# A change to a kernel

A Trainium2 kernel in raw Bass. Each change is traced through the code before it is run; then its result is given, and at the end why.

## The inputs

From the reference program:

~~~python
D_MODEL = 1024
BATCH = 1
SEQ = 128
DEPTH = 2
DEC_BATCH = 1
DEC_SEQ = 512
PAST_LEN = 128
GRID_W = 64
CHUNK = 128
N_EVEN = (DEPTH + 1) // 2
N_ODD = DEPTH // 2
N_SUB = 3
D_FF = 2816
EPS = 1e-6
ROPE_THETA = 10000.0
A_GROUPS = 4
A_DIM = 128
A_WIDTH = A_GROUPS * A_DIM
B_HEADS = 8
B_KV = 2
HEAD_DIM = 64
B_WIDTH = B_HEADS * HEAD_DIM
IN_EVEN = 2 * A_WIDTH + B_WIDTH + 2 * B_KV * HEAD_DIM
MIX_EVEN = A_WIDTH + B_WIDTH
EVEN_SPLITS = (A_WIDTH, 2 * A_WIDTH, 2 * A_WIDTH + B_WIDTH, 2 * A_WIDTH + B_WIDTH + B_KV * HEAD_DIM)
C_HEADS = 4
C_DK = 128
C_DV = 128
C_WIDTH = C_HEADS * C_DV
N_DIR = 2
N_GATES = N_DIR * 2 * C_HEADS
D_GROUPS = 4
D_DIM = 128
D_WIDTH = D_GROUPS * D_DIM
IN_ODD = 2 * C_HEADS * C_DK + 2 * C_WIDTH + N_GATES + D_WIDTH
MIX_ODD = C_WIDTH + D_WIDTH
ODD_SPLITS = (C_HEADS * C_DK, 2 * C_HEADS * C_DK, 2 * C_HEADS * C_DK + C_WIDTH,
              2 * C_HEADS * C_DK + 2 * C_WIDTH, 2 * C_HEADS * C_DK + 2 * C_WIDTH + N_GATES)
~~~

The reference program's inputs, by name, type and shape:

~~~text
x_prompt: float32 [1, 128, 1024]
x_sample: float32 [1, 512, 1024]
c: float32 [1, 1024]
cache_k: float32 [1, 1, 128, 2, 64]
cache_v: float32 [1, 1, 128, 2, 64]
state_C: float32 [1, 1, 2, 4, 128, 128]
state_n: float32 [1, 1, 2, 4, 128]
state_m: float32 [1, 1, 2, 4]
c_ctx: float32 [1024]
norm_gain: float32 [2, 3, 1024]
w_mod: float32 [2, 1024, 9216]
b_mod: float32 [2, 9216]
ffn_w_in: float32 [2, 2, 1024, 5632]
ffn_w_out: float32 [2, 2, 2816, 1024]
w_in_even: float32 [1, 1024, 1792]
w_out_even: float32 [1, 1024, 1024]
spatial_w: float32 [1, 4, 128, 128]
spatial_b: float32 [1, 4, 128]
sgu_gain: float32 [1, 4, 128]
q_gain: float32 [1, 64]
k_gain: float32 [1, 64]
w_in_odd: float32 [1, 1024, 2576]
b_gate_odd: float32 [1, 2, 2, 4]
w_out_odd: float32 [1, 1024, 1024]
~~~

## The kernel

This version passes the check below. Parts that the changes do not touch are left out, as marked.

~~~python
import concourse.bass as bass
from concourse import mybir
from contextlib import ExitStack
import numpy as np
F32 = mybir.dt.float32
F32R = mybir.dt.float32r
ALU = mybir.AluOpType
ACT = mybir.ActivationFunctionType
AX = mybir.AxisListType
P = 128
D = 1024
KT = D // P
T_CTX = 128
T_LAT = 512
T = T_CTX + T_LAT
TT = T // P
HALF = T // 2
# ... lines 18 to 20 left out
D_GROUPS, D_DIM = 4, 128
A_GROUPS, A_DIM = 4, 128
# ... lines 23 to 30 left out
FFN_UNITS = FT + 2 * KT
MIX_EVEN_UNITS = 12
MIX_ODD_UNITS = 14
EPS = 1e-6
# ... lines 35 to 41 stand in the diff
          3 * FFN_UNITS + MIX_EVEN_UNITS + MIX_ODD_UNITS)
EVEN_AT = FFN_UNITS
ODD_AT = 3 * FFN_UNITS + MIX_EVEN_UNITS
def trunk(nc, a, out, mixers=True):
    with ExitStack() as ctx:
        sems = {}
        def sem(name):
            sems[name] = ctx.enter_context(nc.semaphore(name))
            return sems[name]
        arena = [-(-nc.sbuf_base // 64) * 64]
        def place(name, shape, dtype=F32, at=None):
            size = int(np.prod(shape[1:])) * 4
            if at is None:
                at, arena[0] = arena[0], arena[0] + -(-size // 32) * 32
                assert arena[0] <= nc.sbuf_usable_end, (name, arena[0])
            t = nc.alloc_sbuf_tensor_at(name, shape, dtype, offset=at)
            place.at[name] = at
            return t
        place.at = {}
        x = place("x", [P, KT, T])
        h_hi = place("h_hi", [P, KT, T], F32R)
        h_lo = place("h_lo", [P, KT, T], F32R)
        hid_hi = place("hid_hi", [P, CHUNK_TILES[0], T], F32R)
        hid_lo = place("hid_lo", [P, CHUNK_TILES[0], T], F32R)
# ... lines 66 to 68 left out
        mod_raw = place("mod_raw", [P, KT, MOD_COLS])
        mod_acc = place("mod_acc", [P, 2, MOD_COLS])
# ... lines 71 to 74 left out
        silu_c = place("silu_c", [P, KT, 2])
        rows_t = place("rows_t", [P, 72])
        ident = place("ident", [P, P])
# ... lines 78 to 94 stand in the diff
        rows_kept = sem("rows_kept")
        silu_ready = sem("silu_ready")
        ones_set = sem("ones_set")
        x_in = sem("x_in")
# ... lines 99 to 101 left out
        mod_first_in = [sem(f"mod_first_in{r}") for r in range(MOD_PE_BLOCKS)]
        mod_first_sum = sem("mod_first_sum")
# ... lines 104 to 109 left out
        w_used = sem("w_used")
# ... lines 111 to 115 left out
        out_ready = sem("out_ready")
        x_updated = sem("x_updated")
        squared = sem("squared")
# ... lines 119 to 124 stand in the diff
        dve_chain = sem("dve_chain")
        y_turned = sem("y_turned")
        y_kept_act = sem("y_kept_act")
# ... lines 128 to 131 left out
        q_tok = place("q_tok", [P, TT, NH * HD], at=place.at["hid_hi"] + KT * T * 4)
        v_gate = place("v_gate", [P, TT, A_WIDTH], at=place.at["hid_lo"] + KT * T * 4)
        u_gate = place("u_gate", [P, A_GROUPS, T], at=place.at["work_a"])
        o = place.at["mod_raw"]
# ... lines 136 to 141 left out
        assert 15872 <= KT * MOD_COLS * 4
        spatial_raw = place("spatial_raw", [P, A_GROUPS, P], at=place.at["hid_hi"])
        q_feat = place("q_feat", [P, NH // 2, T], at=place.at["h_hi"])
        k_feat = place("k_feat", [P, NKV, KEY_TILES * P], at=place.at["h_hi"] + 10240)
        PROBS = 4
        prob = place("prob", [P, PROBS, T], at=place.at["h_lo"])
        prob_t = place("prob_t", [P, 2, T], at=place.at["h_lo"] + PROBS * T * 4)
        rot = place("rot", [P, T])
# ... lines 150 to 181 left out
        def turned_out(copy, n, *more):
            if n < 4:
                dst = k_feat[:, :, 2 * (n - 1) * P:2 * n * P].rearrange("p g (t k) -> p t g k", t=2)
                src = bank[n % 4][:, :].rearrange("p (t g k) -> p t g k", t=2, g=2)
            else:
                dst = q_feat[:, :, (n - 4) * P:(n - 3) * P]
                src = bank[n % 4][:, :].rearrange("p (j t) -> p j t", j=4)
            return copy(dst, src, *more)
        def fill_ready(eng, base, r):
            u, t = divmod(r, TT)
            if t == TT - 1:
                eng.wait_ge(w_used, base + u + 1)
# ... lines 194 to 197 left out
        def u_tile_ready(eng, m):
            if m == 0:
                eng.wait_ge(u_gate_ready, 1)
            else:
                eng.wait_ge(w_used, EU + N_TOK_UNITS + m)
# ... lines 203 to 254 left out
        tile_ready = sem("tile_ready")
# ... lines 256 to 287 left out
        SEEN = [sum(g[0] == t for g in GROUPS[:n]) for n, (t, _) in enumerate(GROUPS)]
        STATE_GROUPS = [n for n in range(NG) if n < NG - 2]
        def row_of(t, d, h=0):
            return d * 32 + t * CH + h
        def col_view(tile, d, t):
            return tile[:, row_of(t, d):row_of(t, d) + CH]
        def odd_tile_ready(eng, f):
            unit = (0, 2, 6, 8)[f // 4] + f % 4 // 2
            if f % 2 == 0:
                eng.wait_ge(tile_ready, f // 2 + 1)
            else:
                eng.wait_ge(w_used, OU + unit + 1)
        block = ctx.enter_context(nc.Block())
        class Count:
            def __init__(self, eng, s):
                self.eng, self.s, self.base, self.n = eng, s, 0, 0
            def inc(self, ins):
                self.n += 1
                return ins.then_inc(self.s, 1)
            def wait(self, back=0):
                self.eng.wait_ge(self.s, self.base + (self.n - back))
        A_IN, B_IN = CHUNK_TILES
        A_OUT = A_IN + KT
        assert FFN_UNITS == A_OUT + B_IN + KT
# ... lines 312 to 321 stand in the diff
            return [(0, slice(0, HALF)), (1, slice(HALF, T))]
        norm_at = (0, 2, 3, 5) if mixers else (0, 1, 2, 3)
        norm_kind = (0, 1, 2, 3, 4, 5) if mixers else (0, 2, 3, 5)
# ... lines 325 to 327 left out
        PARTS = ((0, slice(0, T_CTX)), (1, slice(T_CTX, T)))
        PIECES = ((0, 0, slice(0, T_CTX), slice(0, T_CTX)),
                  (0, 1, slice(T_CTX, HALF), slice(T_CTX, HALF)),
                  (1, 1, slice(HALF, T), slice(0, HALF)))
        def scaled(kt):
            return (work_a, work_b)[kt // 2 % 2][:, kt % 2, :]
        def mod_col(v, layer, kind, kt):
            return mod[:, v, bass.ds((layer * 3 * N_SUB + kind) * KT + kt, 1)]
        def raw_view(kind, slot):
            if kind == "mix":
                return w_raw[:, :].rearrange("p (s n c) -> p s n c", s=2, c=P)[:, slot]
            if kind == "one":
                return w_raw[:, :].rearrange("p (s n c) -> p s n c", s=2, c=2 * P)[:, slot, :, 0:P]
            n = {"in": 16, "outA": CHUNK_TILES[0], "outB": CHUNK_TILES[1]}[kind]
            return w_raw[:, :].rearrange("p (n c) -> p n c", c=2 * P)[:, 0:n, slot * P:(slot + 1) * P]
        def split_view(w, kind, slot):
            if kind == "one":
                return w[:, slot].rearrange("p (k c) q -> p k c q", c=2)[:, :, 0, :]
            return w[:, slot, 0:{"in": 16, "mix": 16, "outA": CHUNK_TILES[0], "outB": CHUNK_TILES[1]}[kind], :]
        @block.sync
        def _(sp):
            w_in = a["ffn_w_in"].rearrange("l h (k p) n -> l h p k n", p=P)
            w_out = a["ffn_w_out"].rearrange("l h (k p) n -> l h p k n", p=P)
            w_mod = a["w_mod"].rearrange("l (k p) n -> l p k n", p=P)
            def load_pair(f, kind, pair, which):
                if not (isinstance(pair, int) and pair == 0):
                    sp.wait_ge(lo_ready, 2 * pair)
                l, h = divmod(f, 2)
                if kind == "in":
                    dst = w_raw[:, :].rearrange("p (k g c) -> p k g c", k=KT, g=2)
                    for g in range(2):
                        sp.dma_start(dst[:, :, g, :], w_in[l, h][:, :, bass.ts(which + g * (FT // 2), 2 * P)])\
                            .then_inc(raw_in, 16)
                else:
                    k0, n = (0, A_IN) if kind == "outA" else (A_IN, B_IN)
                    dst = w_raw[:, :].rearrange("p (k c) -> p k c", c=2 * P)
                    for i in range(2):
                        ks = slice(i * n // 2, (i + 1) * n // 2)
# ... lines 366 to 374 stand in the diff
            def ffn(f):
                U = FFN_AT[f] // 2
                def run(in_phase, first, last, kind, origin):
                    with sp.Fori(0, (last - first) // 2) as t:
                        load_pair(f, kind, U + first // 2 + t, t + (first - origin[0]) // 2 + origin[1])
                        if in_phase in MOD_PHASES[f]:
                            load_mod(t + MOD_PHASES[f][in_phase] + 1, (f + 1) // 2)
# ... lines 382 to 387 left out
                if f == 0:
                    load_mod(L1_BLOCK - 1, 0)
                run(3, B_OUT + 2, FFN_UNITS, "outB", (B_OUT, 0))
            def load_mix(unit, w, kts, cols):
                if unit % 2 == 0:
                    sp.wait_ge(lo_ready, unit)
                dst = w_raw[:, unit % 2 * 16 * P:(unit % 2 + 1) * 16 * P].rearrange("p (k c) -> p k c", c=2 * P)
                sp.dma_start(dst[:, 0:kts, 0:cols.stop - cols.start], w[:, :, cols]).then_inc(raw_in, 16)
            def even_sp():
# ... lines 397 to 400 left out
                sp.wait_ge(mod_summed, L1_BLOCK)
# ... lines 402 to 408 left out
                for i, (c0, n) in enumerate(starts):
                    if i == 2:
                        sp.wait_ge(w_used, EU)
# ... lines 412 to 420 left out
            def odd_sp():
# ... lines 422 to 426 left out
                for i, c0 in enumerate((0, 256, K, K + 256, V, V + 256, O, O + 256, DD, DD + 256)):
                    load_mix(OU + i, w, KT, slice(c0, c0 + 256))
                    if i == 1:
                        sp.wait_ge(w_used, OU)
# ... lines 431 to 444 left out
                for i in range(4):
                    load_mix(OU + 10 + i, wo, KT, slice(256 * i, 256 * (i + 1)))
# ... lines 447 to 455 left out
            sp.dma_start(ident[:, :], a["identity"]).then_inc(consts_in, 16)
# ... lines 457 to 459 left out
            sp.dma_start(small_rows[0:KT, 2, :], a["c_ctx"].rearrange("(r p) -> r p", p=P)).then_inc(rows_in, 16)
            sp.dma_start(small_rows[KT:2 * KT, 2, :], a["c"].rearrange("b (r p) -> (b r) p", p=P)).then_inc(rows_in, 16)
            sp.dma_start(small_rows[2 * KT:8 * KT, 2, :], a["norm_gain"].rearrange("l s (r p) -> (l s r) p", p=P))\
# ... lines 463 to 478 stand in the diff
            load_pair(1, "in", FFN_AT[1] // 2, 0)
            load_mod(L1_BLOCK, 1)
            ffn(1)
# ... lines 482 to 487 left out
            for t in range(TT):
                sp.wait_ge(y_kept_act, t + 1)
                sp.wait_ge(y_kept_dve, t + 1)
                dst = out["y_prompt"][0] if t == 0 else out["y_sample"][0][(t - 1) * P:t * P, :]
                sp.dma_start(dst, y_rows[:, t, :]).then_inc(stored, 16)
            sp.wait_ge(stored, 16 * TT)
        @block.tensor
        def _(pe):
# ... lines 496 to 500 left out
            def in_unit(f, s, slot, i, fresh=False):
                n = 22 * f + i
                pe.wait_ge(lo_ready, FFN_AT[f] + s + 1)
                if isinstance(i, int) and i == A_IN:
                    pe.wait_ge(x_updated, out_base(f) + KT)
                elif not (isinstance(i, int) and i == 0):
# ... lines 507 to 509 left out
                for g, kt in order:
                    if (g, kt) == (1, 0) and not (isinstance(i, int) and i in (0, A_IN)):
                        pe.wait_ge(prod_done, n)
                    if fresh and g == 0:
                        pe.wait_ge(h_lo_ready, 8 * norm_at[f] + kt + 1)
                    t = 2 * kt + g
                    ins = split_product(
                        [(bank[2 * g + hf][:, 0:HALF], (slice(None), kt, cols)) for hf, cols in halves()],
                        (w_hi[:, slot, t, :], w_lo[:, slot, t, :]), (h_hi, h_lo), kt == 0, kt == KT - 1)
                    if kt == KT - 1:
                        ins.then_inc(g_ready if g == 0 else w_used, 1)
            def out_unit(f, s, slot, kd, chunk):
                pe.wait_ge(lo_ready, FFN_AT[f] + s + 1)
                first = isinstance(kd, int) and kd == 0
                if first:
                    pe.wait_ge(silu_done, 22 * f + (A_IN, FT)[chunk])
                elif isinstance(kd, int) and kd == 1:
# ... lines 527 to 530 left out
                for k in range(n):
                    if first:
                        pe.wait_ge(hid_lo_done, 22 * f + (0, A_IN)[chunk] + k + 1)
                    ins = split_product(
                        [(bank[2 * slot + hf][:, 0:HALF], (slice(None), k, cols)) for hf, cols in halves()],
                        (w_hi[:, slot, k, :], w_lo[:, slot, k, :]), (hid_hi, hid_lo), k == 0, k == n - 1)
                ins.then_inc(w_used, 1)
            def turn_mod(b):
                pe.wait_ge(mod_summed, b + 1)
                for m in range(MOD_TILES):
                    for v in range(2):
                        ins = pe.matmul(bank[MODB][:, 2 * m + v:2 * m + v + 1], mod_acc[:, v, m * P:(m + 1) * P],
                                        ones[:, 0:1], start=True, stop=True)
# ... lines 544 to 552 stand in the diff
                        if phase in MOD_PHASES[f]:
                            turn_mod(t + MOD_PHASES[f][phase])
                        for slot in range(2):
                            body(first + 2 * t + slot, slot)
                for s in range(2):
                    in_unit(f, s, s, s, fresh=s == 0)
                    if f == 1 and s == 0:
                        turn_mod(L1_BLOCK - 1)
                run(0, 2, A_IN, lambda s, slot: in_unit(f, s, slot, s))
                for s in range(A_IN, A_IN + 2):
                    if f == 2 and s == A_IN:
                        turn_mod(MOD_BLOCKS - 1)
# ... lines 565 to 569 left out
                for s in range(B_OUT, B_OUT + 2):
                    if f == 0 and s == B_OUT:
                        turn_mod(L1_BLOCK - 2)
                    out_unit(f, s, s % 2, s - B_OUT, 1)
                run(3, B_OUT + 2, FFN_UNITS, lambda s, slot: out_unit(f, s, slot, s - B_OUT, 1))
            def out_pair(unit, ready_x, first):
                slot = unit % 2
                pe.wait_ge(lo_ready, unit + 1)
                for i in range(2):
                    if ready_x + i >= first + 2:
                        pe.wait_ge(x_updated, ready_x + i - 1)
                    for k in range(KT):
                        ins = split_product(
                            [(bank[2 * i + hf][:, 0:HALF], (slice(None), k, cols)) for hf, cols in halves()],
                            (w_hi[:, slot, 2 * k + i, :], w_lo[:, slot, 2 * k + i, :]), (hid_hi, hid_lo), k == 0, k == KT - 1)
                    ins.then_inc(out_ready if i == 0 else w_used, 1)
            def token_unit(unit, fill0, fresh, taken):
                slot = unit % 2
                pe.wait_ge(lo_ready, unit + 1)
# ... lines 589 to 592 left out
                for t, kt in order:
# ... lines 594 to 598 left out
                    dst = bank[(fill0 + t) % 4][:, 0:2 * P]
# ... lines 600 to 602 left out
                    if kt == KT - 1:
                        ins.then_inc(tok_ready if t < TT - 1 else w_used, 1)
            def feature_tile(unit, i, banks, last_sem):
                slot = unit % 2
                if i == 0:
                    pe.wait_ge(lo_ready, unit + 1)
                for kt in range(KT):
                    ins = split_product(
                        [(bank[banks + hf][:, 0:HALF], (slice(None), kt, cols)) for hf, cols in halves()],
                        (w_hi[:, slot, 2 * kt + i, :], w_lo[:, slot, 2 * kt + i, :]), (h_hi, h_lo), kt == 0, kt == KT - 1)
                ins.then_inc(last_sem, 1)
            def even_pe():
# ... lines 615 to 666 left out
                def turn_probs(i):
# ... lines 668 to 673 left out
                    for j in range(k1 - k0):
                        ins = pe.transpose(bank[4 + j // 4][:, j % 4 * P:(j % 4 + 1) * P],
                                           prob[:, i % PROBS, j * P:(j + 1) * P], ident[:, :])
# ... lines 677 to 703 left out
            def odd_pe():
                def first_pair(unit):
                    pe.wait_ge(lo_ready, unit + 1)
                    for kt in range(KT):
                        pe.wait_ge(h_lo_ready, KT * 4 + kt + 1)
                        for i in range(2):
                            ins = split_product(
                                [(bank[4 + 2 * i + hf][:, 0:HALF], (slice(None), kt, cols)) for hf, cols in halves()],
                                (w_hi[:, unit % 2, 2 * kt + i, :], w_lo[:, unit % 2, 2 * kt + i, :]), (h_hi, h_lo),
                                kt == 0, kt == KT - 1)
                            if kt == KT - 1:
                                ins.then_inc(tile_ready if i == 0 else w_used, 1)
                def feature_pair(unit, f0):
                    for i in range(2):
                        f = f0 + i
                        if f >= 2:
                            kind, n = (f - 2) // 4, (f - 2) % 4
                            pe.wait_ge(tile_kept_act if kind in (0, 2) else tile_kept_dve, (kind // 2) * 4 + n + 1)
                        feature_tile(unit, i, 4 + 2 * (f % 2), tile_ready if i == 0 else w_used)
                def taken(r):
                    if r < 4:
                        pe.wait_ge(gate_dve, 1 if r < 3 else 3)
                    else:
                        pe.wait_ge(tok_kept_dve, 15 + r - 4 + 1)
                first_pair(OU)
                feature_pair(OU + 1, 2)
                pe.wait_ge(gate_dve, 1)
                for t in range(TT):
                    cols = slice(t * P, (t + 1) * P)
# ... lines 733 to 743 left out
                pe.matmul(bank[3][:, GR:2 * GR], ones[:, :], log_f[:, :], start=True, stop=True).then_inc(gate_pe, 1)
# ... lines 745 to 747 left out
                for i in range(2):
                    ins = pe.transpose(bank[0][0:GR, i * P:(i + 1) * P], ab[:, i, :], ident[:, :])
# ... lines 750 to 752 left out
                pe.matmul(bank[1][:, 0:GR], a_max[:, :], ident[0:GR, 0:GR], start=True, stop=True).then_inc(gate_pe, 1)
                feature_pair(OU + 7, 10)
                pe.wait_ge(gate_dve, 5)
                pe.transpose(bank[2][0:GR, 0:P], m_start[:, :], ident[:, :]).then_inc(gate_pe, 1)
# ... lines 757 to 858 left out
            for r in range(3):
                ins = pe.transpose(bank[5][:, r * P:r * P + 72], small_rows[0:72, r, :], ident[0:72, 0:72])
            ins.then_inc(rows_turned, 1)
            pe.wait_ge(x_in, 32)
            for n in range(2 * TT):
# ... lines 864 to 866 left out
                for q in range(4):
                    kt = 4 * half + q
                    ins = pe.transpose(bank[n % 4][:, q * P:(q + 1) * P], x_rows[:, t, kt * P:(kt + 1) * P], ident[:, :])
                ins.then_inc(x_turned, 1)
            pe.wait_ge(silu_ready, 1)
            for r in range(MOD_PE_BLOCKS):
                pe.wait_ge(mod_first_in[r], 16)
# ... lines 874 to 895 stand in the diff
                t, half = divmod(n, 2)
                if n >= 4:
                    pe.wait_ge(y_kept_act if n % 2 == 0 else y_kept_dve, (n - 4) // 2 + 1)
                for q in range(4):
                    kt = 4 * half + q
                    ins = pe.transpose(bank[n % 4 + 4][:, q * P:(q + 1) * P], x[:, kt, t * P:(t + 1) * P], ident[:, :])
                ins.then_inc(y_turned, 1)
        @block.scalar
        def _(act):
            def split_hi(u, slot, pair, kind):
                act.wait_ge(raw_in, 32 * (pair + 1))
                if not (isinstance(u, int) and u < 2):
                    act.wait_ge(w_used, u - 1)
                act.activation(split_view(w_hi, kind, slot), raw_view(kind, slot), ACT.Copy).then_inc(hi_ready, 1)
            def silu(f, i, c):
                act.wait_ge(g_ready, 22 * f + i + 1)
                for hf, cols in halves():
                    ins = act.activation(work_a[:, c, cols], bank[hf][:, 0:HALF], ACT.Silu)
# ... lines 914 to 917 left out
            def square(n, d, c):
                if not (isinstance(d, int) and d < 2):
                    act.wait_ge(square_added, KT * n + d - 1)
                act.activation(work_a[:, c, :], x[:, d, :], ACT.Square).then_inc(squared, 1)
# ... lines 922 to 932 stand in the diff
                        ins = act.activation(h_hi[:, kt, cols], scaled(kt)[:, cols], ACT.Identity, bias=mod_col(v, l, 3 * j, kt))
                    ins.then_inc(h_hi_ready, 1)
            def ffn(f, after):
# ... lines 936 to 946 left out
                def out_step(kind, origin, final):
                    def body(s, slot, pair):
                        split_hi(U + s, slot, pair, kind)
# ... lines 950 to 993 left out
            def even_act():
# ... lines 995 to 1004 left out
                def roots(n, cols, scale):
                    act.wait_ge(stat_ready, n)
                    act.activation(stat[:, cols], stat[:, cols], ACT.Sqrt, scale=scale, bias=eps[:, 0:1]).then_inc(root_ready, 1)
# ... lines 1008 to 1023 left out
                roots(2, slice(n_qk, n_qk + TT * A_GROUPS), 1.0 / A_DIM)
# ... lines 1025 to 1036 left out
                for i in range(N_ATT + 3):
                    if 2 <= i <= N_ATT + 1:
# ... lines 1039 to 1041 left out
                        act.activation(prob_t[:, (i - 2) % 2, 0:n], bank2[2][:, :, :].rearrange("p a b -> p (a b)")[:, 0:n],
                                       ACT.Copy).then_inc(prob_kept, 1)
                    if i < N_ATT:
# ... lines 1045 to 1049 left out
                        src = bank2[i % 2][:, 0, 0:P] if n == P else bank2[i % 2][:, :, 0:n // 2]
                        dst = prob[:, i % PROBS, 0:n] if n == P else prob[:, i % PROBS, :].rearrange("p (a b) -> p a b", a=2)
                        act.activation(dst, src, ACT.Exp, scale=HD ** -0.5, bias=soft[:, 1, i % 4:i % 4 + 1],
# ... lines 1053 to 1059 left out
                norm(2, EU + MIX_EVEN_UNITS + 1, "in")
            def odd_act():
                def keep(f):
                    odd_tile_ready(act, f)
                    dst, func = (q_f, ACT.Copy) if f < 4 else (o_f, ACT.Sigmoid)
                    for hf, cols in halves():
                        ins = act.activation(dst[:, f % 4, cols], bank[4 + 2 * (f % 2) + hf][:, 0:HALF], func)
                    ins.then_inc(tile_kept_act, 1)
                def split(i):
                    split_hi(OU + i, (OU + i) % 2, (OU + i) // 2, "mix")
                act.wait_ge(gate_w_in, 16)
                act.activation(gate_hi[:, :, :], gate_raw[:, :, :], ACT.Copy).then_inc(gate_w_hi, 1)
                keep(0)
# ... lines 1073 to 1078 left out
                act.activation(gate_abs[:, :, :, :], gate_abs[:, :, :, :], ACT.Exp, scale=-1.0).then_inc(gate_act, 1)
                act.wait_ge(gate_act, 1)
                act.activation(gate_abs[:, :, :, :], gate_abs[:, :, :, :], ACT.Ln, bias=ones[:, 0:1]).then_inc(gate_act, 1)
# ... lines 1082 to 1097 left out
                act.activation(hid_hi[:, 4:8, 0:T_CTX], bank[3][:, :].rearrange("p (g t) -> p g t", g=D_GROUPS), ACT.Copy,
                               scale=(T_CTX * D_DIM) ** -0.5).then_inc(four_hi, 1)
                for g in range(D_GROUPS):
                    act.activation(hid_hi[:, 4 + g, T_CTX:T], bank[4 + g][:, :], ACT.Copy, scale=(T_LAT * D_DIM) ** -0.5)\
                        .then_inc(four_hi, 1)
                for n in range(NG):
# ... lines 1104 to 1112 left out
                    for h in range(CH):
                        r = row_of(t, d, h)
                        act.activation(w_pr[:, c, h, :], bank[0][:, h * P:(h + 1) * P], ACT.Exp, scale=-1.0,
                                       bias=m_start[:, r:r + 1])
                    act.activation(e_m[:, c, :], bank[1][:, :], ACT.Exp, scale=-1.0).then_inc(exps_done, 1)
# ... lines 1118 to 1148 left out
        def _(dve):
            chain = Count(dve, dve_chain)
            def split_lo(u, slot, kind):
                dve.wait_ge(hi_ready, u + 1)
                dve.tensor_tensor(split_view(w_lo, kind, slot), raw_view(kind, slot),
                                  split_view(w_hi, kind, slot).bitcast(F32), ALU.subtract).then_inc(lo_ready, 1)
            def product(f, s, i, c):
                dve.wait_ge(silu_done, 22 * f + i + 1)
                dve.wait_ge(w_used, FFN_AT[f] + s + 1)
# ... lines 1158 to 1165 left out
            def update_x(unit, layer, j, d, c):
                if unit is not None:
                    dve.wait_ge(w_used, unit + 1)
                for hf, v, cols, in_bank in PIECES:
                    xs = x[:, d, cols]
                    ins = dve.scalar_tensor_tensor(out=xs, in0=bank[2 * c + hf][:, in_bank],
                                                   scalar=mod_col(v, layer, 3 * j + 2, d), in1=xs,
                                                   op0=ALU.mult, op1=ALU.add)
                ins.then_inc(x_updated, 1)
            def sum_mod(b, kts):
                if kts[0] == 0:
                    dve.wait_ge(mod_in, 16 * (b + 1))
                for kt in kts:
                    for v in range(2):
                        sc = silu_c[:, kt, v:v + 1]
                        if kt == 0:
                            chain.inc(dve.tensor_scalar(mod_acc[:, v, :], mod_raw[:, kt, :], sc, None, ALU.mult))
                        else:
                            chain.wait(back=1)
                            ins = dve.scalar_tensor_tensor(out=mod_acc[:, v, :], in0=mod_raw[:, kt, :], scalar=sc,
                                                           in1=mod_acc[:, v, :], op0=ALU.mult, op1=ALU.add)
                            if kt == KT - 1 and v == 1:
                                ins.then_inc(mod_summed, 1)
                            else:
                                chain.inc(ins)
            def keep_mod(sums, cols, n):
                for v in range(2):
                    chain.inc(dve.tensor_tensor(keep_mod.tmp(v, n), sums[:, :, v], mod_add[:, cols], ALU.add))
                chain.wait()
                for v in range(2):
                    chain.inc(dve.tensor_tensor(mod[:, v, cols], keep_mod.tmp(v, n), mod_mul[:, cols], ALU.mult))
                chain.wait()
            keep_mod.tmp = lambda v, n: mod_tmp[:, v, 0:n] if n <= MOD_TILES else work_b[:, v, 0:n]
            def keep_block(b):
# ... lines 1200 to 1212 stand in the diff
                        ins = dve.scalar_tensor_tensor(out=h_lo[:, kt, cols], in0=scaled(kt)[:, cols],
                                                       scalar=mod_col(v, l, 3 * j, kt),
                                                       in1=h_hi[:, kt, cols].bitcast(F32), op0=ALU.add, op1=ALU.subtract)
                    ins.then_inc(h_lo_ready, 1)
                for kt in range(KT):
                    if kt >= 4:
# ... lines 1219 to 1229 stand in the diff
                chain.inc(dve.memset(ss[:, :], 0.0))
            def add_sq(n, d, c):
                dve.wait_ge(squared, KT * n + d + 1)
                if isinstance(d, int) and d == 0:
                    chain.wait()
                else:
                    dve.wait_ge(square_added, KT * n + d)
                dve.tensor_tensor(ss[:, :], ss[:, :], work_a[:, c, :], ALU.add).then_inc(square_added, 1)
            def ffn(f, after):
                U, (l, h) = FFN_AT[f], divmod(f, 2)
                def run(phase, first, last, body):
                    turns = (last - first) // 2
                    per = 4 + 2 * KT - 1 if phase in MOD_PHASES[f] else 0
                    start = chain.base + chain.n
                    with dve.Fori(0, turns) as t:
                        chain.base, chain.n = start + t * per, 0
                        for slot in range(2):
                            s = first + 2 * t + slot
                            body(s, slot)
                            if phase in MOD_PHASES[f]:
                                b = t + MOD_PHASES[f][phase]
                                if slot == 0:
                                    sum_mod(b, range(KT // 2, KT))
                                else:
                                    keep_block(b)
                                    sum_mod(b + 1, range(KT // 2))
                        assert chain.n == per, (chain.n, per)
                    chain.base, chain.n = start + turns * per, 0
                def in_step(shift):
                    def body(s, slot):
                        product(f, s - 2, s - 2 + shift[0], slot)
                        split_lo(U + s, slot, "in")
                        hidden_lo(f, s - 2 + shift[0], slot, s - 2 - shift[1])
                    return body
                def out_step(kind, origin, chunk):
# ... lines 1265 to 1271 left out
                def add_in_loop(n, d, c):
                    dve.wait_ge(squared, KT * n + d + 1)
                    dve.wait_ge(square_added, KT * n + d)
                    dve.tensor_tensor(ss[:, :], ss[:, :], work_a[:, c, :], ALU.add).then_inc(square_added, 1)
# ... lines 1276 to 1301 left out
                chain.wait()
# ... lines 1303 to 1311 left out
            def do(ins):
                chain.inc(ins)
                chain.wait()
# ... lines 1315 to 1324 left out
            def even_dve():
# ... lines 1326 to 1404 left out
                for t in range(TT):
                    src = v_gate[:, t, :].rearrange("p (g c) -> p g c", g=A_GROUPS)
                    scale = gate_stat[:, t * A_GROUPS:(t + 1) * A_GROUPS].unsqueeze(2).to_broadcast([P, A_GROUPS, A_DIM])
# ... lines 1408 to 1414 left out
                for g in range(A_GROUPS):
# ... lines 1416 to 1419 left out
                    flat = bank2[g][:, :, :].rearrange("p a b -> p (a b)")[:, 0:T].rearrange("p (t q) -> p t q", q=P)
                    sg = rot[:, :].rearrange("p (t q) -> p t q", q=P)
                    do(dve.scalar_tensor_tensor(out=sg, in0=flat, scalar=rows_t[:, 64 + g:65 + g],
                                                in1=spatial_bias[:, g, :].unsqueeze(1).to_broadcast([P, TT, P]),
                                                op0=ALU.mult, op1=ALU.add))
                    dve.tensor_tensor(u_gate[:, g, :], u_gate[:, g, :], rot[:, :], ALU.mult).then_inc(spatial_gated, 1)
# ... lines 1426 to 1429 left out
                for i in range(N_ATT + 4):
                    if i < N_ATT:
# ... lines 1432 to 1434 left out
                        src = bank2[i % 2][:, 0, 0:P] if n == P else bank2[i % 2][:, :, 0:n // 2]
                        do(dve.tensor_reduce(soft[:, 0, i % 4:i % 4 + 1], src, AX.X if n == P else AX.XY, ALU.max))
                        dve.tensor_scalar(soft[:, 1, i % 4:i % 4 + 1], soft[:, 0, i % 4:i % 4 + 1], -HD ** -0.5, None,
                                          ALU.mult).then_inc(max_ready, 1)
                    if 1 <= i <= N_ATT:
# ... lines 1440 to 1442 left out
                        do(dve.reciprocal(soft[:, 2, c:c + 1], soft[:, 2, c:c + 1]))
                        dve.tensor_scalar(prob[:, (i - 1) % PROBS, 0:n], prob[:, (i - 1) % PROBS, 0:n], soft[:, 2, c:c + 1], None,
                                          ALU.mult).then_inc(prob_ready, 1)
                    if i >= 4 and (i - 4) % NH == NH - 1:
                        t = (i - 4) // NH
                        cols = slice(t * P, (t + 1) * P)
# ... lines 1449 to 1453 left out
            def odd_dve():
                def split(i):
                    split_lo(OU + i, (OU + i) % 2, "mix")
                def keep(f):
                    odd_tile_ready(dve, f)
                    dst, scale = (k_f, DK ** -0.5) if f < 8 else (d_f, 1.0)
                    for hf, cols in halves():
                        ins = dve.tensor_scalar(dst[:, f % 4, cols], bank[4 + 2 * (f % 2) + hf][:, 0:HALF], scale, None, ALU.mult)
                    ins.then_inc(tile_kept_dve, 1)
                def keep_v(r):
                    fill_ready(dve, OU + 4, r)
                    u, t = divmod(r, TT)
                    dve.tensor_copy(v_t[:, t, 2 * P * u:2 * P * (u + 1)], bank[r % 4][:, 0:2 * P]).then_inc(tok_kept_dve, 1)
                gate_v = gates[:, :, :].rearrange("p t (d k h) -> p t d k h", d=2, k=2)
# ... lines 1468 to 1474 left out
                chain.inc(dve.memset(log_f[:, :], 0.0))
                chain.inc(dve.memset(ab[:, :, :], 0.0))
                chain.inc(dve.memset(m_start[:, :], 0.0))
# ... lines 1478 to 1481 left out
                do(dve.tensor_tensor(gates[:, :, :], bank[0][:, 0:16 * TT].rearrange("p (t c) -> p t c", c=16),
                                     gate_bias[:, :].unsqueeze(1).to_broadcast([P, TT, 16]), ALU.add))
                for d in range(2):
                    f = gate_v[:, :, d, 1, :]
                    ins = dve.scalar_tensor_tensor(out=gate_abs[:, :, d, :], in0=f, scalar=-1.0, in1=f, op0=ALU.mult, op1=ALU.max)
# ... lines 1487 to 1499 left out
                for d in range(2):
                    b = bank[3][:, 32 * d:32 * d + TT * CH].rearrange("p (t h) -> p t h", h=CH)
                    chain.inc(dve.tensor_tensor(per_dir(ab[:, 0, :], d), gate_v[:, :, d, 0, :], b, ALU.subtract))
# ... lines 1503 to 1516 left out
                chain.wait()
                chain.inc(dve.tensor_copy(a_max[0:32, :], c_rows[0:32, P - 1:P].to_broadcast([32, P])))
                dve.tensor_copy(a_max[32:GR, :], c_rows[32:GR, 0:1].to_broadcast([32, P])).then_inc(gate_dve, 1)
# ... lines 1520 to 1522 left out
                for d in range(2):
# ... lines 1524 to 1526 left out
                    for t, nxt in [(0, None)] + list(zip(order[:-1], order[1:])):
                        top = gate_abs[:, 0, 0, :]
                        do(dve.tensor_tensor(top, col_view(m_start, d, t), col_view(a_top, d, t), ALU.max))
                        dst = m_end[:, d, :] if nxt is None else col_view(m_start, d, nxt)
# ... lines 1531 to 1595 left out
                def finish(n):
# ... lines 1597 to 1608 left out
                    else:
                        dve.tensor_tensor(hs, den4, num, ALU.mult).then_inc(h_done, 1)
# ... lines 1611 to 1614 left out
                    if t == 0:
                        chain.inc(dve.tensor_copy(c_end[d][:, :, :], bank[6][:, :].rearrange("p (h k) -> p h k", h=CH)))
                        chain.inc(dve.tensor_copy(n_end[:, d, :], bank[7][:, 0:CH]))
                        chain.wait()
                        dve.sem_inc(end_kept, 1)
                        dve.sem_inc(st_taken, 1)
                    else:
                        last = P - 1 if d == 0 else 0
                        for h in range(CH):
                            ins = dve.scalar_tensor_tensor(out=state[:, d, h, :], in0=state[:, d, h, :],
                                                           scalar=w_pr[:, c, h, last:last + 1],
                                                           in1=bank[6 + h // 2][:, h % 2 * 2 * P:(h % 2 + 1) * 2 * P],
                                                           op0=ALU.mult, op1=ALU.add)
# ... lines 1628 to 1635 left out
                for h in range(CH):
                    dve.tensor_tensor(h_sum[:, h, :], h_sum[:, h, :], o_f[:, h, :], ALU.mult).then_inc(h_final, 1)
# ... lines 1638 to 1643 left out
            dve.memset(eps[:, :], EPS)
            dve.memset(ones[:, :], 1.0).then_inc(ones_set, 1)
            chain.inc(dve.memset(mod_mul[:, :], 1.0))
            clear_ss()
            dve.wait_ge(rows_turned, 1)
            for l in range(DEPTH):
                chain.inc(dve.tensor_copy(mod_add[:, l * 72:(l + 1) * 72], bank[5][:, l * P:l * P + 72]))
            dve.tensor_copy(rows_t[:, :], bank[5][:, 2 * P:2 * P + 72]).then_inc(rows_kept, 1)
            dve.wait_ge(rows_kept, 1)
            chain.wait()
# ... lines 1654 to 1656 left out
            chain.inc(dve.tensor_scalar(add_v[:, :, 1, :], add_v[:, :, 1, :], 1.0, None, ALU.add))
            for j in (0, 2):
                chain.inc(dve.memset(mul_v[:, :, j, 2, :], 0.5))
            chain.inc(dve.tensor_copy(mul_s[:, :, 1, :], rows_t[:, 2 * KT:8 * KT].rearrange("p (s c) -> p s c", c=KT)))
            for n in range(1, 2 * TT, 2):
                dve.wait_ge(x_turned, n + 1)
                dve.tensor_copy(x[:, 4:8, n // 2 * P:(n // 2 + 1) * P],
                                bank[n % 4][:, :].rearrange("p (k t) -> p k t", k=4)).then_inc(x_kept_dve, 1)
# ... lines 1665 to 1675 stand in the diff
            ffn(1, (norm_at[2], "in"))
            ffn(2, (norm_at[2] + 1, "mix" if mixers else "in"))
            if mixers:
# ... lines 1679 to 1683 left out
def constants():
# ... lines 1685 to 1695 left out
    after = (k[:, None] > k[None, :]).astype(np.float32)
    return {"dft_c": np.stack([np.cos(ang_c), -np.sin(ang_c), np.sin(ang_c)]).astype(np.float32),
            "dft_t": np.stack([np.cos(ang_t), np.sin(ang_t)]).astype(np.float32),
            "masks": np.stack([after * np.float32(1e30), after.T * np.float32(1e30), 1 - after, 1 - after.T]).astype(np.float32),
            "identity": np.eye(P, dtype=np.float32), "rope": rope.astype(np.float32)}
_INS = ["x_prompt", "x_sample", "c", "cache_k", "cache_v", "state_C", "state_n", "state_m", "c_ctx", "norm_gain", "w_mod",
        "b_mod", "ffn_w_in", "ffn_w_out", "w_in_even", "w_out_even", "spatial_w", "spatial_b", "sgu_gain", "q_gain",
        "k_gain", "w_in_odd", "b_gate_odd", "w_out_odd"]
_OUTS = [("y_prompt", (1, T_CTX, D)), ("y_sample", (1, T_LAT, D)),
         ("new_cache_k", (1, 1, T_CTX, B_KV, HEAD_DIM)), ("new_cache_v", (1, 1, T_CTX, B_KV, HEAD_DIM)),
         ("new_state_C", (1, 1, 2, 4, P, P)), ("new_state_n", (1, 1, 2, 4, P)), ("new_state_m", (1, 1, 2, 4))]
def kernel(**inputs):
# ... lines 1708 to 1712 left out
    given = {name: nc.dram_tensor(name, v.shape, mybir.dt.from_np(v.dtype), kind="ExternalInput").ap()
# ... lines 1714 to 1718 left out
~~~

## The check

Each version is built for the chip and then run in the instruction-level simulator with its race detector on. The run must end, and the outputs must be finite and agree with the reference within bounds. A version can fail by a data race, a semaphore race, a deadlock, NaN or inf, wrong values, a read of memory that it has not written, or a refusal by the build. The simulator fills memory that was never written with NaN and refuses most reads of bytes that still belong to an earlier tile. The race detector takes semaphore waits and drains, with what follows from them, as order. Queue order serves between TensorE's matmuls and transposes, except in the row-tile case below; on another engine it does not order a compute instruction's write after an earlier compute instruction's read, whatever the distance. It also counts as data races, when nothing orders them, two engines on one PSUM bank and 32-partition quadrant, reads included; two matmuls from different row tiles of one tiling mode into one bank and quadrant; and two Pool instructions in which different Q7 cores both read or both write the same 16 partitions, the cores being counted from each operand's start partition. A wait on an engine's compute instruction covers its earlier compute instructions. Most reads of SBUF or PSUM bytes last written under another tensor's name are refused, padding included.

## Change 1, to the kernel above

~~~diff
--- before.py
+++ after.py
@@ -35,7 +35,7 @@
 N_MOD = 3 * N_SUB * D
 MOD_COLS = 512
 MOD_TILES = MOD_COLS // P
-MOD_PE_BLOCKS = 4
+MOD_PE_BLOCKS = 3
 MOD_BLOCKS = DEPTH * N_MOD // MOD_COLS - MOD_PE_BLOCKS
 MC = DEPTH * N_MOD // P
 FFN_AT = (0, FFN_UNITS + MIX_EVEN_UNITS, 2 * FFN_UNITS + MIX_EVEN_UNITS,
@@ -78,17 +78,20 @@
         ones = place("ones", [P, P])
         eps = place("eps", [P, 1])
         table_call = place("table_call", [P, 1])
+        rms = place("rms", [P, TT])
         work_a = place("work_a", [P, 2, T])
         work_b = place("work_b", [P, 2, T])
         ss = place("ss", [P, T])
         x_rows = place("x_rows", [P, TT, D], at=place.at["h_hi"])
         y_rows = place("y_rows", [P, TT, D], at=place.at["h_hi"])
         mod_first = [place(f"mod_first{r}", [P, KT, MOD_COLS], at=place.at["hid_hi"] + r * KT * MOD_COLS * 4)
-                     for r in range(3)] + [mod_raw]
+                     for r in range(MOD_PE_BLOCKS)]
         small_rows = place("small_rows", [P, 3, P], at=place.at["w_hi"])
         bank2 = [ctx.enter_context(nc.psum_tensor(f"banks{2 * i}_{2 * i + 1}", [P, 2, 512], F32)) for i in range(4)]
         bank = [bank2[i // 2][:, i % 2, :] for i in range(8)]
-        MODB, SUMS = 4, (6, 7)
+        MODB = 4
+        token_sums = bank[MODB][:, P:P + TT]
+        rms_inverse = bank2[3][:, :, :].rearrange("p a b -> p (a b)")[:, 0:T]
         consts_in = sem("consts_in")
         rows_in = sem("rows_in")
         rows_turned = sem("rows_turned")
@@ -119,6 +122,8 @@
         square_added = sem("square_added")
         sums_ready = sem("sums_ready")
         rms_ready = sem("rms_ready")
+        inverse_ready = sem("inverse_ready")
+        inverse_spread = sem("inverse_spread")
         scaled_ready = sem("scaled_ready")
         h_hi_ready = sem("h_hi_ready")
         h_lo_ready = sem("h_lo_ready")
@@ -312,10 +317,10 @@
         B_OUT = A_OUT + B_IN
         A_TURNS, OUT_TURNS, B_TURNS = (A_IN - 2) // 2, (KT - 2) // 2, (B_IN - 2) // 2
         PER_FFN = A_TURNS + OUT_TURNS + B_TURNS
-        L1_BLOCK = PER_FFN + 2
+        L1_BLOCK = 1 + PER_FFN + 2
         assert L1_BLOCK == N_MOD // MOD_COLS - MOD_PE_BLOCKS
         assert L1_BLOCK + PER_FFN + A_TURNS + 1 == MOD_BLOCKS
-        MOD_PHASES = ({0: 0, 1: A_TURNS, 2: A_TURNS + OUT_TURNS},
+        MOD_PHASES = ({0: 1, 1: 1 + A_TURNS, 2: 1 + A_TURNS + OUT_TURNS},
                       {p: L1_BLOCK + o for p, o in enumerate((0, A_TURNS, A_TURNS + OUT_TURNS))},
                       {0: L1_BLOCK + PER_FFN}, {})
         def halves():
@@ -366,9 +371,7 @@
                         src = w_out[l, h][:, k0 + ks.start:k0 + ks.stop, bass.ts(which, 2 * P)]
                         sp.dma_start(dst[:, ks, :], src).then_inc(raw_in, 16)
             def load_mod(b, lay):
-                if isinstance(b, int) and b == 0:
-                    sp.wait_ge(mod_first_sum, 1)
-                else:
+                if not (isinstance(b, int) and b == 0):
                     sp.wait_ge(mod_summed, b)
                 cols = b + (MOD_PE_BLOCKS - lay * (N_MOD // MOD_COLS))
                 sp.dma_start(mod_raw[:, :, :], w_mod[lay][:, :, bass.ts(cols, MOD_COLS)]).then_inc(mod_in, 16)
@@ -463,16 +466,14 @@
                 .then_inc(rows_in, 16)
             sp.dma_start(small_rows[64:68, 2, :], a["sgu_gain"].rearrange("e g p -> (e g) p")).then_inc(rows_in, 16)
             sp.dma_start(small_rows[68:72, 2, :], a["identity"][0:4, :]).then_inc(rows_in, 16)
-            for r in range(2):
+            sp.dma_start(x_rows[:, 0, :], a["x_prompt"][0]).then_inc(x_in, 16)
+            sp.dma_start(x_rows[:, 1:TT, :], a["x_sample"][0].rearrange("(t p) d -> p t d", p=P)).then_inc(x_in, 16)
+            for r in range(MOD_PE_BLOCKS):
                 sp.dma_start(mod_first[r][:, :, :], w_mod[0][:, :, r * MOD_COLS:(r + 1) * MOD_COLS])\
                     .then_inc(mod_first_in[r], 16)
-            sp.dma_start(x_rows[:, 0, :], a["x_prompt"][0]).then_inc(x_in, 16)
-            sp.dma_start(x_rows[:, 1:TT, :], a["x_sample"][0].rearrange("(t p) d -> p t d", p=P)).then_inc(x_in, 16)
-            for r in range(2, MOD_PE_BLOCKS):
-                sp.dma_start(mod_first[r][:, :, :], w_mod[0][:, :, r * MOD_COLS:(r + 1) * MOD_COLS])\
-                    .then_inc(mod_first_in[r], 16)
+            load_mod(0, 0)
             load_pair(0, "in", 0, 0)
-            load_mod(0, 0)
+            load_mod(1, 0)
             ffn(0)
             if mixers:
                 even_sp()
@@ -544,9 +545,15 @@
                 ins.then_inc(mod_turned, 1)
             def sum_squares(n):
                 pe.wait_ge(square_added, KT * (n + 1))
-                for hf, cols in halves():
-                    ins = pe.matmul(bank[SUMS[hf]][:, 0:HALF], ones[:, :], ss[:, cols], start=True, stop=True)
+                for t in range(TT):
+                    ins = pe.matmul(token_sums[:, t:t + 1], ss[:, t * P:(t + 1) * P], ones[:, 0:1], start=True, stop=True)
                 ins.then_inc(sums_ready, 1)
+            def spread_inverse(n):
+                pe.wait_ge(inverse_ready, n + 1)
+                for t in range(TT):
+                    ins = pe.matmul(rms_inverse[:, t * P:(t + 1) * P], rms[:, t:t + 1].to_broadcast([P, P]), ident[:, :],
+                                    start=True, stop=True)
+                ins.then_inc(inverse_spread, 1)
             def ffn(f):
                 def run(phase, first, last, body):
                     with pe.Fori(0, (last - first) // 2) as t:
@@ -874,22 +881,30 @@
                 for m in range(MOD_TILES):
                     o = 2 * (MOD_TILES * r + m)
                     for kt in range(KT):
-                        ins = pe.matmul(bank[MODB][:, o:o + 2], mod_first[r][:, kt, m * P:(m + 1) * P],
+                        ins = pe.matmul(bank[5][:, o:o + 2], mod_first[r][:, kt, m * P:(m + 1) * P],
                                         silu_c[:, kt, :], start=kt == 0, stop=kt == KT - 1)
+                if r == 1:
+                    sum_squares(0)
             ins.then_inc(mod_first_sum, 1)
-            sum_squares(0)
+            spread_inverse(0)
+            turn_mod(0)
             ffn(0)
             sum_squares(1)
+            spread_inverse(1)
             if mixers:
                 even_pe()
                 sum_squares(2)
+                spread_inverse(2)
             ffn(1)
             sum_squares(norm_at[2])
+            spread_inverse(norm_at[2])
             ffn(2)
             sum_squares(norm_at[2] + 1)
+            spread_inverse(norm_at[2] + 1)
             if mixers:
                 odd_pe()
                 sum_squares(5)
+                spread_inverse(5)
             ffn(3)
             pe.wait_ge(x_updated, out_base(3) + 16)
             for n in range(2 * TT):
@@ -922,11 +937,9 @@
             def norm(n, unit, kind):
                 l, j = divmod(norm_kind[n], N_SUB)
                 act.activation(table_call[:, :], eps[:, :], ACT.Sqrt)
+                act.wait_ge(sums_ready, n + 1)
+                act.activation(rms[:, :], token_sums, ACT.Sqrt, scale=1.0 / D, bias=eps[:, 0:1]).then_inc(rms_ready, 1)
                 split_hi(unit, 1, unit // 2, kind)
-                act.wait_ge(sums_ready, n + 1)
-                for hf, cols in halves():
-                    act.activation(ss[:, cols], bank[SUMS[hf]][:, 0:HALF], ACT.Sqrt, scale=1.0 / D, bias=eps[:, 0:1])\
-                        .then_inc(rms_ready, 1)
                 for kt in range(KT):
                     act.wait_ge(scaled_ready, KT * n + kt + 1)
                     for v, cols in PARTS:
@@ -1200,13 +1213,14 @@
                 dve.wait_ge(mod_turned, b + 1)
                 keep_mod(bank[MODB][:, 0:2 * MOD_TILES].rearrange("p (m v) -> p m v", v=2),
                          bass.ts(b + MOD_PE_BLOCKS, MOD_TILES), MOD_TILES)
+            def invert(n):
+                dve.wait_ge(rms_ready, n + 1)
+                dve.reciprocal(rms[:, :], rms[:, :]).then_inc(inverse_ready, 1)
             def norm(n, unit, kind):
                 l, j = divmod(norm_kind[n], N_SUB)
-                split_lo(unit, 1, kind)
-                for hf, cols in halves():
-                    dve.wait_ge(rms_ready, 2 * n + hf + 1)
-                    chain.inc(dve.reciprocal(ss[:, cols], ss[:, cols]))
-                chain.wait()
+                if n > 0:
+                    invert(n)
+                dve.wait_ge(inverse_spread, n + 1)
                 def low(kt):
                     dve.wait_ge(h_hi_ready, KT * n + kt + 1)
                     for v, cols in PARTS:
@@ -1219,11 +1233,13 @@
                         dve.wait_ge(h_lo_ready, KT * n + kt - 3)
                     for v, cols in PARTS:
                         ins = dve.scalar_tensor_tensor(out=scaled(kt)[:, cols], in0=x[:, kt, cols],
-                                                       scalar=mod_col(v, l, 3 * j + 1, kt), in1=ss[:, cols],
+                                                       scalar=mod_col(v, l, 3 * j + 1, kt), in1=rms_inverse[:, cols],
                                                        op0=ALU.mult, op1=ALU.mult)
                     ins.then_inc(scaled_ready, 1)
                     if kt >= 1:
                         low(kt - 1)
+                    if kt == KT - 2:
+                        split_lo(unit, 1, kind)
                 low(KT - 1)
                 clear_ss()
             def clear_ss():
@@ -1665,11 +1681,14 @@
             for d in range(KT):
                 add_sq(0, d, d % 2)
             split_lo(0, 0, "in")
+            invert(0)
+            sum_mod(0, range(KT))
             dve.wait_ge(mod_first_sum, 1)
             n_first = MOD_PE_BLOCKS * MOD_TILES
-            keep_mod(bank[MODB][:, 0:2 * n_first].rearrange("p (m v) -> p m v", v=2), slice(0, n_first), n_first)
+            keep_mod(bank[5][:, 0:2 * n_first].rearrange("p (m v) -> p m v", v=2), slice(0, n_first), n_first)
+            keep_block(0)
             norm(0, 1, "in")
-            sum_mod(0, range(KT // 2))
+            sum_mod(1, range(KT // 2))
             ffn(0, (1, "mix" if mixers else "in"))
             if mixers:
                 even_dve()
~~~

### Trace

1. Diff inventory.
- `MOD_PE_BLOCKS` 4→3, so `MOD_BLOCKS` is 36-3=33.
- New SBUF tile `rms` [P,5]; `mod_first` no longer aliases `mod_raw`.
- `token_sums` is bank 4 columns 128..132; `rms_inverse` is banks 6 and 7, flat columns 0..639.
- New semaphores `inverse_ready`, `inverse_spread`.
- `L1_BLOCK` and `MOD_PHASES` shift by one.
- `load_mod` loses the `mod_first_sum` wait; the x loads move before the modulation loads; `load_mod(0,0)` and `load_mod(1,0)` are issued.
- PE: `sum_squares` gives per-token sums, `spread_inverse` is added, first modulation sums move to bank 5, `turn_mod(0)` is added.
- ACT: `norm` takes one root into `rms` before `split_hi`.
- DVE: `invert`, `norm` reads `rms_inverse`, `split_lo` moves to kt==6, and the prologue is reordered.

2. Do the block counts agree? A_IN+B_IN=22, since `MOD_BLOCKS` ends in a B-free sum: PER_FFN=(22-4)/2+3=12. L1_BLOCK=1+12+2=15, and 18-3=15. Then 15+12+A_TURNS+1=33 gives A_TURNS=5, as 14+12+5+1=32 did before. Phases of ffn 0 take blocks 1..12, then `turn_mod(L1_BLOCK - 2)`=13 and `turn_mod(L1_BLOCK - 1)`=14. Block 0 is turned in the prologue. The counts meet.

3. Is `mod_raw` loaded safely without the removed wait? The removed wait guarded `mod_first[3]`, which was `mod_raw`. Only r=0..2 remain, in `hid_hi` onward. `load_mod(0,0)` therefore writes fresh bytes. `load_mod(1,0)` waits `mod_summed` 1, which comes from the last instruction of `sum_mod(0, range(KT))`. In ffn(0), `load_mod(t + 1 + 1, 0)` starts at block 2 and waits `mod_summed` 2. This closes.

4. Does the prologue deadlock? PE runs r=0, then r=1, then `sum_squares(0)` waiting `square_added` 8. DVE makes the 8 additions, splits unit 0, and waits `rms_ready` 1. ACT gives it from `token_sums` after `sums_ready` 1. DVE then sums block 0 and waits `mod_first_sum`, raised after r=2. PE's `spread_inverse(0)` waits `inverse_ready` 1, already given. `turn_mod(0)` waits `mod_summed` 1, already given. `keep_block(0)` waits `mod_turned` 1. No cycle appears.

5. Bank 4 in the prologue: PE writes sums, ACT reads them, PE later writes `turn_mod(0)`. ACT's read raises `rms_ready`, DVE raises `inverse_ready`, PE waits on that before `turn_mod(0)`. Ordered. Bank 5: DVE's copies of `mod_add` and `rows_t` precede `rows_kept`; PE writes bank 5 after `silu_ready`. ACT's wait ahead of that increment is in left-out lines, though silu of `rows_t` data needs it.

6. Are the new matmuls right? `token_sums[:, t]` = ss_t.T @ ones, giving 128 tokens by 1. `spread_inverse` has stationary entry [k,m]=rms[k,t] and identity as moving operand, giving rms[n,t] on every partition. Destinations: t=0..3 fill bank 6 (columns 0..511), t=4 lands at column 512, the start of bank 7. No matmul crosses a bank. The DVE instruction has x in SBUF and only one PSUM tensor, which is legal.

7. Reuse of `ss` and `rms`: `clear_ss` comes after DVE's wait on `inverse_spread`, which follows PE's reads of `ss` and, in this spread, of `rms`. ACT's next `rms` write waits the next `sums_ready`, behind DVE's later additions. Ordered.

8. Does the later `split_lo` starve anyone? In norm(0,1) it produces `lo_ready` 2, while PE's first unit waits only for `lo_ready` 1, already given by `split_lo(0,0)`. ACT's `split_hi` precedes its kt loop, so `hi_ready` arrives before kt==6. No cycle.

9. Who else writes banks 6 and 7 while DVE still reads `rms_inverse`? Formerly the inverse stood in `ss`, in SBUF, for all eight kt. Now each kt=0..7 reads banks 6 and 7. In FFN units the banks are `2 * g + hf` and `2 * slot + hf`, that is 0..3: no overlap. `token_unit` uses `bank[(fill0 + t) % 4]`, also 0..3. The even mixer's opening order is left out.

10. The odd mixer: PE runs `spread_inverse(norm_at[2] + 1)`, n=4, then `odd_pe()`, whose first act is `first_pair(OU)`. It waits `lo_ready` OU+1, then for kt=0 `h_lo_ready` KT*4+1 = 33. Then i=0 writes banks 4 and 5, and i=1 writes `bank[4 + 2 * i + hf]` = banks 6 and 7.

11. Where is DVE at `h_lo_ready` 33? In `norm(4)` the order is scaled(0), scaled(1), low(0), scaled(2), low(1), and so on. The 33rd increment comes from low(0). After it DVE still executes scaled(2)..scaled(7), each with `in1=rms_inverse[:, cols]`. Their waits are `h_hi_ready`, from kt=4 `h_lo_ready` KT*n+kt-3, and `hi_ready` for the split at kt==6; none is raised by PE.

12. Could PE's other wait hold it back? By the pattern of norm(0,1), where unit 0 is split before the norm, the norm splits the second unit of the pair. `lo_ready` OU+1 needs only unit OU. Even the split at kt==6 would leave scaled(7) after it. Meanwhile PE's wait for kt=1 is behind its kt=0 matmuls to banks 6 and 7. Nothing orders these matmuls with scaled(2).

13. Consequence: PE writes banks 6 and 7 on all four quadrants while DVE reads them, a PSUM collision by the Trainium skill's PSUM page (same bank and quadrant, two engines). The start matmul at kt=0 also replaces the inverse values, so h for kt≥2 can be wrong too. The race detector should report the unordered pair ahead of any output comparison.

14. Weighing: the prologue, counts and ffn phases close. The one firm fault is the odd mixer's first pair over the still-read `rms_inverse`; it stands on printed lines and on every schedule the order is missing. Wrong values and NaN would be later symptoms of the same missing order. The forecast is a data race in PSUM banks 6 and 7.

Verdict before the run: it fails with a data race (chance of passing: 4 in 100).

### Result

The version failed with a data race.

~~~text
PsumBankConflict: PSUM bank conflict (core 0): PE WRITE(banks6_7) and the earlier DVE READ(banks6_7) both use PSUM bank 6, partitions 0-31, and nothing orders them: the earlier instruction is DVE instruction #1653 and engine PE is only synchronized with DVE instructions through #1647.
Prior Instruction I-15299 : DVE TensorScalarPtr out=[dt.float32@work_b_71_set+768:[[1280, 128], [1, 512]]] in=[dt.float32@x_49_set+2048:[[5120, 128], [1, 512]], dt.float32@mod_59_set+251:[[288, 128], [1, 1]], dt.float32@banks6_7_set+128:[[1024, 128], [1, 512]]] op0=AluOpType.mult reverse0=False op1=AluOpType.mult reverse1=False apply_transpose=False is_tensor_scalar_addr=False is_scalar_tensor_tensor=True is_tensor_tensor_scan=False negate_second_output=False  update:S[scaled_ready]++1
Current Instruction I-7294 :  PE Matmult out=[dt.float32@banks6_7_set:[[1024, 128], [1, 320]]] in=[dt.float32r@h_hi_50_set:[[5120, 128], [1, 320]], dt.float32r@w_hi_55_set+128:[[4096, 128], [1, 128]]] start_tensor_calc=True stop_tensor_calc=False tile_size=(128, 128) tile_position=(0, 0) 
~~~

## Trying a fix

Steps 10 to 13 found it. The message's DVE read, `x` offset 2048, is scaled(3) of norm 4, columns 128 onward. PE's `w_hi` offset 128 is `kt` 0, `i` 1 of `first_pair(OU)`. The repair tried here orders that first write of banks 6 and 7 behind the eighth scaling, DVE's last `rms_inverse` read.

~~~diff
--- before.py
+++ after.py
@@ -715,4 +715,6 @@
                         pe.wait_ge(h_lo_ready, KT * 4 + kt + 1)
                         for i in range(2):
+                            if (kt, i) == (0, 1):
+                                pe.wait_ge(scaled_ready, KT * 5)
                             ins = split_product(
                                 [(bank[4 + 2 * i + hf][:, 0:HALF], (slice(None), kt, cols)) for hf, cols in halves()],
~~~

Each norm raises `scaled_ready` eight times, so 40 marks scaled(7) of norm 4, and its increment covers both parts and all earlier reads. DVE and ACT need nothing further from PE to reach it: `split_hi` for the second unit waits only on finished units, so no cycle appears. The `i` 0 tile in banks 4 and 5 stays free. What remains is a hidden conflict in left-out mixer lines, or in norm 5, which looks clear. Chance of passing: 87 in 100.

The patched version passed the check.

The run confirms that the wait for `scaled_ready` 40 cures the collision; the patched version was not run on a chip. "Stays free" holds for `i` 0 at `kt` 0 alone: queue order puts its later products behind the wait, an overlap given up. Finishing `i` 0 over all `kt` first would keep it. "Waits only on finished units" omits `raw_in`, and norm 4's unit was guessed from left-out lines.

## Why change 1 failed

The deciding rule, that two engines may not meet unordered on one bank and quadrant, stands in the check and the Trainium skill's PSUM page. Before the change ACT alone read the sums there and put roots into `ss`, in SBUF; DVE's products waited for `rms_ready`, so `low(0)` followed those reads. By that page an overlap on a chip raises `PSUM_COLLISION` and corrupts data, and the matmul can also overwrite unread inverses (not run).

The trace in hindsight. The forecast was right. Steps 10 and 11 decided it, and both hold. Step 2 gives a false reason for its 22: A_IN+B_IN is FT, by `FFN_UNITS = FT + 2 * KT` and the assert on `A_OUT + B_IN + KT`, and does not follow from `MOD_BLOCKS`; its counts are right. Step 5 leaned on left-out lines for the silu order, step 9 left the even mixer's opening open, and step 12 guessed that unit OU is split before the norm; the message shows that PE did get past that wait. The patched version's pass settles the simulator's view of the prologue, the block counts and the even opening, since the patch leaves them alone.

To carry over. When a value that was copied to SBUF is now read straight from PSUM, list every later reader of those banks and check that the next access by another engine to the same bank and 32-partition quadrant is ordered after the last read, not only after an early pass of the same loop.
